# A change to a kernel

A Trainium2 kernel in raw Bass. Each change is traced through the code before it is run; then its result is given, and at the end why.

## The inputs

From the reference program:

~~~python
D_MODEL = 1024
BATCH = 1
SEQ = 256
DEPTH = 2
GRID_W = 64
CTX_LEN = 256
HEAD_DIM = 64
MIX_WIDTH = D_MODEL
A_HEADS = 6
A_KV = 2
A_WINDOW = 128
A_BLOCK = 128
B_HEADS = 4
B_KV = 2
B_BLOCK = 128
C_HEADS = 6
NA_KH = 8
NA_KW = 16
D_FF = 2816
ROPE_THETA = 10000.0
EPS = 1e-6
N_MOD = 9
NEG = -1e30
KV_WIDTHS = (A_KV, A_KV, B_KV, B_KV, C_HEADS, C_HEADS)
W_IN_COLS = MIX_WIDTH + sum(KV_WIDTHS) * HEAD_DIM
DEPTH_2 = 1
RWKV_HEADS = 8
RWKV_HEAD_DIM = 64
RWKV_DIM = RWKV_HEADS * RWKV_HEAD_DIM
RWKV_W_LORA = 64
RWKV_A_LORA = 64
RWKV_G_LORA = 128
RWKV_GN_EPS = 64e-5
MLA_HEADS = 8
MLA_Q_LORA = 256
MLA_KV_LORA = 128
MLA_NOPE_DIM = 64
MLA_ROPE_DIM = 32
MLA_V_DIM = 64
MLA_DIM = MLA_HEADS * MLA_V_DIM
ROPE_BASE = 10000.0
DIFF_HEADS = 4
DIFF_QK_DIM = 64
DIFF_V_DIM = 2 * DIFF_QK_DIM
DIFF_DIM = DIFF_HEADS * DIFF_V_DIM
REL_BUCKETS = 32
REL_MAX_DISTANCE = 128
CONV_WIDTH = 3
N_BRANCHES = 3
Q_BLOCK = 128
NORM_EPS = 1e-6
MLA_COLS = MLA_Q_LORA + MLA_KV_LORA + MLA_ROPE_DIM
def setup_inputs(seed=0):
    out = dict(first_inputs(seed))
    for name, value in second_inputs(seed + 1).items():
        if name != "x":
            out[name + "_2"] = value
    return out
def setup_inputs(seed=0):
    import zlib
    import numpy as np
    out = dict(_drawn_inputs(seed))
    spreads = {}
    factors = {'norm_ffn1': 8.0,
     'norm_mix': 8.0,
     'q_norm_glob': 8.0,
     'k_norm_glob': 8.0,
     'sink_win': 8.0,
     'rpb_nbr': 8.0,
     'norm_ffn2': 8.0,
     'b_gate_2': 2.699,
     'rwkv_w2_2': 38.654,
     'rwkv_a0_2': 5.447,
     'rwkv_k_k_2': 22.506,
     'rwkv_k_a_2': 3.374,
     'rwkv_ln_w_2': 16.006,
     'rwkv_ln_b_2': 36.051,
     'mla_q_norm_2': 8.0,
     'mla_kv_norm_2': 7.249,
     'diff_subln_2': 12.447,
     'ffn_conv_b_2': 13.861,
     'norm_ffn_2': 5.307}
    for name, (base, spread) in spreads.items():
        noise = np.random.default_rng([zlib.crc32(name.encode()), seed]).standard_normal(out[name].shape)
        drawn = base * np.exp(spread * noise) if base else spread * noise
        out[name] = jnp.asarray(drawn.astype(out[name].dtype))
    for name, factor in factors.items():
        out[name] = (out[name] * factor).astype(out[name].dtype)
    return out
~~~

## The kernel

This version passes the check below. Parts that the changes do not touch are left out, as marked.

~~~python
import numpy as np
import concourse.bass as bass
from concourse import mybir
from concourse.alu_op_type import AluOpType as ALU
F32 = mybir.dt.float32
F32R = mybir.dt.float32r
I32 = mybir.dt.int32
ACT = mybir.ActivationFunctionType
AX = mybir.AxisListType
P = 128
D = 1024
KC = D // P
S = 256
T = 2 * S
FF = 2816
FC = FF // P
L1 = 2
# ... lines 18 to 22 left out
NBR_ROWS = 4
NBR_COLS = 64
NBR_DR = 2 * NBR_ROWS - 1
RPB_W = 31
SKEW = 128
CH = 64
NCH = S // CH
RH = 8
MH = 8
MN, MR = 64, 32
DH = 4
NBUCKET = 32
# ... lines 35 to 42 left out
IN_TILES = [("q", 3), ("k", 1), ("q", 4), ("v", 1), ("q", 5), ("k", 2), ("v", 2), ("q", 6), ("k", 3), ("v", 3),
            ("q", 7), ("k", 4), ("v", 4), ("q", 0), ("k", 0), ("v", 0), ("q", 1), ("q", 2)]
# ... lines 45 to 74 left out
        self.at, self.n = {}, 0
    def add(self, name, width):
        self.at[name] = self.n
# ... lines 78 to 133 left out
CC = const_columns()
# ... lines 135 to 156 left out
    kc = np.arange(NBR_COLS)[None, :]
# ... lines 158 to 174 left out
def bucket_starts():
    n = np.arange(0, 256)
    nf = np.maximum(n, 1).astype(np.float32)
    large = 16 + (np.log(nf / np.float32(16)) / np.float32(np.log(8.0)) * 16).astype(np.int32)
    b = np.where(n < 16, n, np.minimum(large, NBUCKET - 1))
    return [int(n[b >= k][0]) for k in range(1, NBUCKET)]
# ... lines 181 to 196 left out
    at = L1 * ADA_PANELS * P * ADA_TILES * P
    g, j = 0, ADA_FIRST
    for p in out:
        p.offset, p.first, p.first_ada = at, g, j
# ... lines 201 to 205 left out
PHASES, STREAM_SIZE = phases()
PHASE = {p.name: p for p in PHASES}
# ... lines 208 to 222 left out
    kind, l = name if isinstance(name, tuple) else (name, 0)
# ... lines 224 to 226 left out
    if kind in ("up1", "up2"):
        f = "ffn" + kind[2]
        return np.concatenate([tiles(inp[f"w_{f}_gate"][l]), tiles(inp[f"w_{f}_up"][l])], 2)
    if kind in ("down1", "down2"):
# ... lines 231 to 307 left out
    small = np.concatenate([
        uq.reshape(P, -1), ukv.reshape(P, -1),
        np.concatenate([np.asarray(inp["rwkv_w2_2"][0]), np.asarray(inp["rwkv_a2_2"][0])], 0),
        np.asarray(inp["rwkv_g2_2"][0])], 1)
# ... lines 312 to 320 left out
SM_UQ, SM_UKV = 0, 2 * MH * P
SM_WA = SM_UKV + 2 * MH * MN
SM_G = SM_WA + 512
SM_N = SM_G + 512
class Engine:
    def __init__(self, nc, queue, name):
        self.q, self.sem, self.n, self.seen = queue, nc.alloc_semaphore(name), 0, {}
    def after(self, *marks):
        for m in marks:
            if m is None:
                continue
            if isinstance(m, list):
                self.after(*m)
                continue
            sem, value = m
            if self.seen.get(sem.name, 0) < value:
                self.q.wait_ge(sem, value)
                self.seen[sem.name] = value
    def do(self, instruction):
        self.n += 1
        instruction.then_inc(self.sem, 1)
        return (self.sem, self.n)
# ... lines 343 to 357 left out
class Stream:
    def __init__(self, nc, e, source, buffers):
        self.nc, self.e, self.source = nc, e, source
        self.raw, self.hi, self.lo = buffers
        self.s_raw = [nc.alloc_semaphore(f"panel_loaded_{i}") for i in range(2)]
        self.s_hi = nc.alloc_semaphore("weights_hi_done")
        self.s_lo = nc.alloc_semaphore("weights_lo_done")
        self.s_ada = nc.alloc_semaphore("ada_panel_multiplied")
        self.s_pe = nc.alloc_semaphore("panel_multiplied")
        self.s_ev = nc.alloc_semaphore("group_evacuated")
        self.groups = 0
        self.slot, self.there, self.before = {}, {}, {}
# ... lines 370 to 376 left out
        self.s_first = [nc.alloc_semaphore(f"first_ada_panel_loaded_{j}") for j in range(ADA_FIRST)]
        for kind in (self.slot, self.there, self.before):
            kind["ada"] = [None] * ADA_FIRST
        for ph in PHASES:
# ... lines 381 to 384 left out
    def load(self, kind, n, k, offset, tiles):
        sp, size = self.nc.sync, P * tiles * P
        slot = self.slot[kind][n.base]
        before = self.before[kind][n.base]
        if before is not None:
            values = [b[1] if b else None for b in self.before[kind]]
            sp.wait_ge(before[0], n.of(values))
        at = k.times(size).plus(offset)
        sp.dma_start(self.raw[slot][:, 0:tiles * P], self.source[bass.ds(at, size)].rearrange("(p n) -> p n", p=P))\
            .then_inc(self.s_raw[slot], 16)
    def load_first(self, j, dst):
# ... lines 396 to 402 stand in the diff
                    self.load("own", Count(ph.first + k.base, k.step, k.reg), k, ph.offset, ph.tiles)
                if k.base < ph.mod:
                    j = Count(ph.first_ada + k.base, k.step, k.reg)
                    self.load("ada", j, j, 0, ADA_TILES)
            lead = 2 if ph.mod in (0, ph.n) else ph.mod + 2
# ... lines 408 to 413 stand in the diff
                        panel(Count(lead + k, 2, i))
                for k in range(lead + 2 * loops, ph.n):
                    panel(Count(k))
    def panels_done(self, name):
        return PHASE[name].first + PHASE[name].n
    def split(self, ph, j):
        a, v = self.e.A.q, self.e.V.q
        s = Count(ph.first + j.base, j.step, j.reg)
        raw, to, n = self.raw[self.slot["own"][s.base]], s.base % 2, ph.tiles * P
        a.wait_ge(self.s_raw[self.slot["own"][s.base]], s.of(self.there["own"]))
        if not s.static() or s.base >= 2:
            a.wait_ge(self.s_pe, s.plus(-1))
        a.activation(self.hi[to][:, 0:n], raw[:, 0:n], ACT.Copy).then_inc(self.s_hi, 1)
        v.wait_ge(self.s_hi, s.plus(1))
        v.tensor_tensor(self.lo[to][:, 0:n], raw[:, 0:n], self.hi[to][:, 0:n].bitcast(F32),
                        ALU.subtract).then_inc(self.s_lo, 1)
    def split_piece(self, ph, k, piece):
        a, v = self.e.A, self.e.V
        g = ph.first + k
        slot, to, half = self.slot["own"][g], g % 2, ph.tiles * P // 2
        cols = slice(half * (piece // 2), half * (piece // 2) + half)
        if piece == 0:
            a.q.wait_ge(self.s_raw[slot], self.there["own"][g])
            if g >= 2:
                a.q.wait_ge(self.s_pe, g - 1)
            self.first_half = a.do(a.q.activation(self.hi[to][:, cols], self.raw[slot][:, cols], ACT.Copy))
        elif piece == 2:
            a.q.activation(self.hi[to][:, cols], self.raw[slot][:, cols], ACT.Copy).then_inc(self.s_hi, 1)
        else:
            if piece == 1:
                v.after(self.first_half)
            else:
                v.q.wait_ge(self.s_hi, g + 1)
            r = v.q.tensor_tensor(self.lo[to][:, cols], self.raw[slot][:, cols], self.hi[to][:, cols].bitcast(F32),
                                  ALU.subtract)
            if piece == 3:
                r.then_inc(self.s_lo, 1)
# ... lines 451 to 453 left out
    def split_hi(self, ph, k, i):
        a, g, cols = self.e.A, ph.first + k, self.quarter(ph, i)
        slot, to = self.slot["own"][g], g % 2
        if i == 0:
            a.q.wait_ge(self.s_raw[slot], self.there["own"][g])
            a.q.wait_ge(self.s_pe, g - 1)
# ... lines 460 to 465 left out
    def split_lo(self, ph, k, i):
        v, g, cols = self.e.V, ph.first + k, self.quarter(ph, i)
        slot, to = self.slot["own"][g], g % 2
# ... lines 469 to 472 left out
        r = v.q.tensor_tensor(self.lo[to][:, cols], self.raw[slot][:, cols], self.hi[to][:, cols].bitcast(F32),
# ... lines 474 to 480 stand in the diff
        pe = self.e.T.q
        n_groups = ph.n // ppg
        assert ph.n == n_groups * ppg
        g0 = self.groups
        def group(m):
            par = (g0 + m.base) % 2
            G = Count(g0 + m.base, m.step, m.reg)
# ... lines 488 to 499 left out
            for part in range(ppg):
# ... lines 501 to 511 left out
                pe.wait_ge(self.s_lo, panel.plus(1))
                if part == 0 and (not G.static() or G.base >= 2):
                    pe.wait_ge(self.s_ev, G.plus(-1))
                multiply(par, part, panel.base % 2).then_inc(self.s_pe, 1)
# ... lines 516 to 532 left out
        m = n_groups - 1
        done = Count(ph.first + ph.n)
# ... lines 535 to 540 stand in the diff
        if second:
            second(Count(m), (g0 + m) % 2)
            third(Count(m), (g0 + m) % 2)
# ... lines 544 to 546 left out
def build(nc, ins, out):
    class e:
        pass
    e.T = Engine(nc, nc.tensor, "pe_done")
    e.A = Engine(nc, nc.scalar, "act_done")
# ... lines 552 to 557 left out
    const = sb("const", [P, CC.kept])
# ... lines 559 to 583 left out
    def vcol(name, k=0, width=1):
        o = VC.at[name] + k
        return vec[:, o:o + width]
# ... lines 587 to 595 left out
    s_vec, s_const, s_tok = [nc.alloc_semaphore(n) for n in ("vectors_loaded", "constants_loaded", "tokens_loaded")]
    st = Stream(nc, e, ins["stream"], (raw, whi, wlo))
    ar = Arena()
    first_ada = [ar.new(f"first_ada{j}", [P, SLAB]) for j in range(ADA_FIRST)]
    sp = nc.sync
    sp.dma_start(vec[:, :], ins["vec"]).then_inc(s_vec, 16)
    for j in range(2):
        st.load_first(j, first_ada[j][:, :])
    sp.dma_start(h[:, :, :], ins["tokens"]).then_inc(s_tok, 16)
    sp.dma_start(const[:, :], ins["const"][:, 0:CC.kept]).then_inc(s_const, 16)
    for j in range(2, 6):
        st.load_first(j, first_ada[j][:, :])
# ... lines 608 to 614 stand in the diff
    skew = nc.dram_tensor("skew", [(NBR_COLS + 1) * rows * SKEW], F32, kind="Internal").ap()
    pool = e.G
# ... lines 617 to 621 left out
    for l in range(L1):
        for hh in range(6):
            o = (l * 6 + hh) * NBR_DR
            pool.q.dma_start(stage[o:o + NBR_DR, pad:pad + RPB_W],
                             ins["rpb"][l, hh, 7 - (NBR_ROWS - 1):7 + NBR_ROWS, :]).then_inc(s_rpb, 16)
# ... lines 627 to 641 left out
    s_row = nc.alloc_semaphore("mod_rows_copied")
    s_fold = nc.alloc_semaphore("mod_rows_folded")
    s_mod = nc.alloc_semaphore("mod_biased")
# ... lines 645 to 693 left out
    st.ada, st.ada_last = (lambda j, fold: ada_panel(j)), ada_last
# ... lines 695 to 711 left out
    s_sq = nc.alloc_semaphore("square_done")
    s_ss = nc.alloc_semaphore("square_added")
# ... lines 714 to 718 left out
        par = k.base % 2
        if not k.static() or k.base >= 2:
            act.q.wait_ge(s_ss, k.plus(-1))
        src = h[:, c, 0:n]
# ... lines 723 to 733 left out
    def last_squares(n, marks, count=None, weighted=None, then=None):
# ... lines 735 to 754 left out
    def norm_scale(n, twice=False, then=None):
# ... lines 756 to 783 left out
        marks = [None, None]
# ... lines 785 to 797 left out
    def norm(streams, coeff, then, twice=False, rd=None):
        rd = rd or norm_scale(streams * S, twice, then)
        scale_bank = [banks[5 if twice else 4], banks[5]]
        ph = PHASE[then] if then else None
# ... lines 802 to 808 stand in the diff
        def columns(c, s):
            return (slice(None), c, slice(s * S, s * S + S))
        def by_two(t):
            return t.rearrange("p (a t) -> p a t", a=2)
        def wide(t, g):
            return by_two(t[:, g[0][0], 0:T]) if streams == 2 else t[:, g[0][0]:g[1][0] + 1, 0:S]
# ... lines 815 to 821 stand in the diff
                    yield mark
                return
            factors = by_two(bank_pairs[2][:, :])[:, :, 0:S] if streams == 2 else \
# ... lines 825 to 835 left out
        def narrow_lo(g, par, done):
            for i, (c, s) in enumerate(g):
                dve.after(done[i])
                B = coeff(c, s)[1]
                src, high = sil[par][:, i * S:i * S + S], u_hi[columns(c, s)].bitcast(F32)
# ... lines 841 to 851 left out
        def wide_lo(g, par, done):
            dve.after(done[0])
# ... lines 854 to 863 stand in the diff
                before[0](*before[1:])
                free[1 - par] = ready[before[1][0][0]]
            before = (narrow_lo if slim else wide_lo, g, par, done)
# ... lines 867 to 878 left out
    def three(dst, w, x, start, stop):
        pe.q.matmul(dst, w[0], x[0], start=start, stop=False)
        pe.q.matmul(dst, w[0], x[1], start=False, stop=False)
        return pe.q.matmul(dst, w[1], x[0], start=False, stop=stop)
    def pair_products(par, slot, x, n, ready=None):
# ... lines 884 to 889 left out
        for kc in range(KC):
# ... lines 891 to 895 left out
    def tile_of(slot, t, width=P):
        return (whi[slot][:, t * P:t * P + width], wlo[slot][:, t * P:t * P + width])
    def chunk_of(pair, c, lo, hi):
        return (pair[0][:, c, lo:hi], pair[1][:, c, lo:hi])
    u = (u_hi, u_lo)
    s_sil = nc.alloc_semaphore("gate_activated")
    s_hh = nc.alloc_semaphore("hidden_hi_done")
    s_hl = nc.alloc_semaphore("hidden_lo_done")
    hidden_count = [0]
    far = Arena()
    hidden = [far.new(f"hidden_{n}", [P, FC, T], F32R) for n in ("hi", "lo")]
    far.at = 0
# ... lines 908 to 910 left out
    def finish_hidden(n, dst, sq0):
        def finish(m, par, G):
            k = Count(sq0 + m.base, m.step, m.reg)
            act.q.wait_ge(st.s_ev, G.plus(1))
            act.q.activation(dst[0][:, at(m), 0:n], prod[par][:, 0:n], ACT.Copy).then_inc(s_hh, 1)
            dve.q.wait_ge(s_hh, k.plus(1))
            dve.q.tensor_tensor(dst[1][:, at(m), 0:n], prod[par][:, 0:n],
                                dst[0][:, at(m), 0:n].bitcast(F32), ALU.subtract).then_inc(s_hl, 1)
        return finish
    def gate_up(name, n, ready, x, hidden):
        h0 = hidden_count[0]
        first = [ready]
        def multiply(par, part, slot):
            return pair_products(par, slot, x, n, first.pop() if first else None)
        def evacuate(m, par, G, done):
            k = Count(h0 + m.base, m.step, m.reg)
            act.q.wait_ge(st.s_pe, at(done))
# ... lines 928 to 931 left out
            if not k.static() or k.base >= 2:
# ... lines 933 to 939 stand in the diff
        root_table()
        pe.after((s_hl, hidden_count[0] - 1))
        def multiply(par, part, slot):
            for t in range(11):
                kc = part * 11 + t
# ... lines 945 to 949 left out
        def evacuate(m, par, G, done):
            dve.q.wait_ge(st.s_pe, at(done))
            k = Count(q0 + m.base, m.step, m.reg)
            weighted = vec[:, bass.ds(m.plus(VC.at[weight]), 1)] if weight else None
            if m.static() and m.base == KC - 1:
                marks = residual_parts(at(m), banks[2 * par], n, lambda s: gates(m, s), G)
                last_squares(n, marks, k, weighted, then)
                return
# ... lines 958 to 964 stand in the diff
            lo, hi = s * S, (s + 1) * S
            r = dve.q.scalar_tensor_tensor(out=h[:, m, lo:hi], in0=bank[:, lo:hi], scalar=gate(s),
                                           in1=h[:, m, lo:hi], op0=ALU.mult, op1=ALU.add)
        return r
    def residual_parts(m, bank, n, gate, G):
        marks = []
        for s in range(n // S):
            lo, hi = s * S, (s + 1) * S
# ... lines 973 to 987 left out
    top.at = arena_size - MAP_BYTES
    rel = top.new("rel_bias_map", [P, DH, 3 * P])
    dist = top.new("distance", [P, 3 * P])
    bucket = top.new("bucket_step", [P, 3 * P])
    steps = top.new("bucket_steps", [P, DH, NBUCKET])
    pcol = top.new("pos_col", [P, 2], I32)
    pcolf = top.new("pos_col_f", [P, 2])
    top.at = arena_size - MAP_BYTES
    prow = top.new("pos_row", [P, S], I32)
    def bias_map():
        s_pos = nc.alloc_semaphore("positions_loaded")
# ... lines 999 to 1005 stand in the diff
        z = pool.do(pool.q.tensor_tensor(steps[:, :, 1:NBUCKET], table[:, :, 1:NBUCKET], table[:, :, 0:NBUCKET - 1],
                                     ALU.subtract))
        for qt in range(2):
            w = (qt + 1) * P
            pool.after(z)
            z = pool.do(pool.q.tensor_scalar(dist[:, qt * P:qt * P + w], bucket[:, 0:w], pcolf[:, qt:qt + 1], -1.0,
                                             ALU.subtract, ALU.mult))
        pool.after(z)
# ... lines 1014 to 1020 stand in the diff
                                                 ALU.is_ge, ALU.mult))
                pool.after(z)
                z = pool.do(pool.q.tensor_tensor(rel[:, hh, :], rel[:, hh, :], bucket[:, :], ALU.add))
        return z
    first_scale = norm_scale(T)
    st.split(PHASES[0], Count(0))
    ada_panels_first(ADA_PART + 1, ADA_FIRST)
    ada_last(ADA_FIRST - 1)
    mod_scales(0, 0)
    for l in range(L1):
        last = l == L1 - 1
        ready = norm(2, mod_coeff(l, 0), ("up1", l)) if l else norm(2, mod_coeff(l, 0), None, rd=first_scale)
# ... lines 1033 to 1041 left out
        ready = norm(2, mod_coeff(l, 1), ("in", l))
# ... lines 1043 to 1050 left out
        tab = ar.new(f"tables{l}", [P, CC.at["causal"] - CC.kept])
# ... lines 1052 to 1062 left out
        s_tab = nc.alloc_semaphore(f"tables_loaded{l}")
        pool.q.dma_start(tab[:, :], ins["const"][:, CC.kept:CC.at["causal"]]).then_inc(s_tab, 16)
        tab_ready = (s_tab, 16)
        s_nbr = nc.alloc_semaphore(f"nbr_bias_loaded{l}")
# ... lines 1067 to 1071 left out
        for half in range(2):
            for hh in range(6):
# ... lines 1074 to 1077 left out
                pool.q.dma_start(dst, src).then_inc(s_nbr, 16)
                n_nbr += 16
        nbr_loaded = (s_nbr, n_nbr)
        if last:
            map_ready = bias_map()
# ... lines 1083 to 1090 left out
        in_first, out_first = PHASE[("in", l)].first, PHASE[("out", l)].first
# ... lines 1092 to 1094 left out
        def next_bank():
            j = jobs_done[0] % 2
            jobs_done[0] += 1
            pe.after(bank_free[j])
            return j, banks[6 + j]
        def q_cols(kind):
            return qn if kind == "q" else T
# ... lines 1102 to 1107 left out
        def in_tile(i):
            kind, c = IN_TILES[i]
            n, g = q_cols(kind), in_first + i // 2
            j, bank = next_bank()
            if i % 2 == 0:
# ... lines 1113 to 1120 stand in the diff
                elif kc == KC - 1:
# ... lines 1122 to 1135 stand in the diff
                    r = act.do(act.q.activation(v_feat[:, :], bank[:, :], ACT.Copy))
                elif (kind, c) in squares:
# ... lines 1138 to 1142 left out
                else:
                    r = act.do(act.q.activation(kT[:, c, :], bank[:, :], ACT.Copy))
# ... lines 1145 to 1151 stand in the diff
            pe.after(evacuated["v", c])
            for t in range(4):
# ... lines 1154 to 1156 left out
            def evacuate():
# ... lines 1158 to 1160 left out
            waiting.append(evacuate)
        def head_sums():
# ... lines 1163 to 1171 left out
            def evacuate():
# ... lines 1173 to 1187 left out
            waiting.append(evacuate)
        def key_norm():
# ... lines 1190 to 1199 left out
            waiting.append(evacuate)
        turned = {}
        def turn(kind, c):
# ... lines 1203 to 1216 left out
            waiting.append(evacuate)
# ... lines 1218 to 1224 left out
        def out_tile(i):
# ... lines 1226 to 1228 left out
            if i % 4 == 0:
                pe.q.wait_ge(st.s_lo, g + 1)
            step = 2 if qn == T else 4
            for k in range(4):
# ... lines 1233 to 1235 left out
                if k == 3 and i % 4 == 3:
                    r.then_inc(st.s_pe, 1)
# ... lines 1238 to 1247 left out
            def evacuate():
# ... lines 1249 to 1257 left out
            waiting.append(evacuate)
        waiting = []
        def flush():
# ... lines 1261 to 1267 stand in the diff
                    yield from v_turn(1)
                    for x in (("q", 3), ("k", 1), ("q", 4)):
# ... lines 1270 to 1289 left out
        ahead, all_heads_left = [0.0], [False]
# ... lines 1291 to 1302 left out
        marks = [dict() for _ in units]
# ... lines 1304 to 1434 left out
        for _ in work:
            pass
        streams = 1 if last else 2
        ready = norm(streams, mod_coeff(l, 2), ("up2", l))
# ... lines 1439 to 1452 left out
    def scaled_rows(gain, rd, chunks=range(KC)):
# ... lines 1454 to 1457 left out
    hidden_free = (st.s_pe, PHASE[("down2", L1 - 1)].first + 16)
    ready = norm(1, lambda c, s: (both_gains[:, c:c + 1], None), "rwkv_in", twice=True)
# ... lines 1460 to 1463 left out
    AR = ar.new("decayed_kk_r", [P, 4, NCH, 2, CH])
# ... lines 1465 to 1476 stand in the diff
    halves = [slice(0, 64), slice(64, 128)]
    def flat4(t):
        return t.rearrange("p c t -> p (c t)")
    mix = ar.new("mixed", [P, 14, S])
    dec = ar.new("decay", [P, 4, S])
    aa = ar.new("a", [P, 4, S])
    gg = ar.new("g", [P, 4, S])
    kk = ar.new("kk", [P, 4, S])
    bonus = ar.new("bonus", [P, 4, S])
    Pb = ar.new("decay_products", [P, 4, NCH, CH + 1])
# ... lines 1487 to 1489 left out
    TT = ar.new("inverse_t", [P, 4, S])
    St, W1, U = [t[:, 0:4 * CH].rearrange("p (c t) -> p c t", c=4) for t in (sil[0], prod[0], prod[1])]
# ... lines 1492 to 1498 stand in the diff
    roots = sb("token_roots", [P, 16])
# ... lines 1500 to 1505 left out
    trig = place("trig", [P, 4, S], trig_at)
# ... lines 1507 to 1513 stand in the diff
    dve.after(*zs)
# ... lines 1515 to 1518 left out
    s_side = nc.alloc_semaphore("side_panel_evacuated")
    mixed, side_at, side_quarters = {}, [0], [0]
# ... lines 1521 to 1527 left out
    def side_target(n, b):
        if n == 0:
            return banks[2 + b][:, 0:S]
        return banks[6 + n % 2][:, b * S:(b + 1) * S]
    def side_quarter(n, q):
        name, k = side_list[n]
        g = PHASE[name].first + k
        slot, b = g % 2, q // 2
        if q == 0:
# ... lines 1537 to 1545 stand in the diff
            else:
                r = three(side_target(n, b), tile_of(slot, b * KC + kc), chunk_of(u, kc, 0, S), kc == 0, kc == KC - 1)
        if q == 3:
            r.then_inc(st.s_pe, 1)
    def side_evac(n):
        name, k = side_list[n]
        act.q.wait_ge(st.s_pe, PHASE[name].first + k + 1)
# ... lines 1553 to 1568 left out
        if name == "diff_in":
# ... lines 1570 to 1572 left out
            else:
                dst, c = (qd, 2 * k) if k < 2 else (kd, 2 * k - 4)
# ... lines 1575 to 1610 left out
    def dense(quarters):
        for _ in range(quarters):
            next(side, None)
            side_quarters[0] += 1
# ... lines 1615 to 1618 left out
    R, K_, V_ = mix[:, 0:4, :], mix[:, 4:8, :], mix[:, 8:12, :]
    ang, turns, cos_t, sin_t = [trig[rp, i, :] for i in range(4)]
    def angles():
        dve.after(pr_ready)
        z = dve.do(dve.q.tensor_copy(ang, prow[rp, :]))
        act.after(z)
        dve.after(z)
        z = dve.do(dve.q.tensor_scalar(ang, ang, cst("inv_freq", 1)[rp], None, ALU.mult))
        dve.after(z)
        z = dve.do(dve.q.tensor_scalar(turns, ang, float(np.float32(1 / (2 * np.pi))), ROUND, ALU.mult, ALU.add))
        dve.after(z)
        z = dve.do(dve.q.tensor_scalar(turns, turns, ROUND, None, ALU.subtract))
        for part_of_turn in TWO_PI:
            dve.after(z)
            z = dve.do(dve.q.scalar_tensor_tensor(out=ang, in0=turns, scalar=-part_of_turn, in1=ang, op0=ALU.mult, op1=ALU.add))
        dve.after(z)
        pi = float(np.nextafter(np.float32(np.pi), np.float32(0)))
        z = dve.do(dve.q.tensor_scalar(ang, ang, pi, -pi, ALU.min, ALU.max))
        act.after(z)
        z = act.do(act.q.activation(cos_t, ang, ACT.Abs))
        dve.after(z)
        z = dve.do(dve.q.tensor_scalar(cos_t, cos_t, -1.0, float(np.pi / 2), ALU.mult, ALU.add))
        lv = vcol("lambda", 0, 4 * HD).rearrange("p (a b d) -> p a b d", a=2, b=2)
        t = dve.do(dve.q.tensor_tensor(lamt[:, :].rearrange("p (a d) -> p a d", a=2), lv[:, :, 0, :], lv[:, :, 1, :], ALU.mult))
        dve.after(t)
        lam_sums = dve.do(dve.q.tensor_reduce(out=lam[:, 0:2], in_=lamt[:, :].rearrange("p (a d) -> p a d", a=2), axis=AX.X,
                                              op=ALU.add))
        dve.do(dve.q.tensor_scalar(query_gain[:, :], vcol("mla_q_norm", 0, 2), MLA_SCALE, None, ALU.mult))
        act.after(z)
# ... lines 1648 to 1660 stand in the diff
        z = pe.q.matmul(banks[c][:, 0:S], wag[0:64, c * P:(c + 1) * P], mix[0:64, 12, :], start=True, stop=True)
    zdone = pe.do(z)
# ... lines 1663 to 1674 left out
    for c in range(4):
        z = pe.q.matmul(banks[c][:, 0:S], wag[:, 512 + c * P:512 + (c + 1) * P], mix[:, 13, :], start=True, stop=True)
    gdone = pe.do(z)
# ... lines 1678 to 1695 stand in the diff
        for c in range(4):
            for t in range(2):
# ... lines 1698 to 1719 left out
    z1 = dve.do(dve.q.memset(Pb[:, :, :, 0:1], 1.0))
    dve.after(z0, dc)
    for c in range(4):
# ... lines 1723 to 1728 stand in the diff
    for i in range(2):
        kkn = dve.do(dve.q.tensor_tensor(flat4(kk[:, :, :])[:, 512 * i:512 * i + 512], flat4(kk[:, :, :])[:, 512 * i:512 * i + 512],
# ... lines 1731 to 1734 left out
    dve.after(t)
    kp = dve.do(dve.q.scalar_tensor_tensor(out=flat4(K_), in0=flat4(vT[:, :, :]), scalar=1.0, in1=flat4(K_),
# ... lines 1737 to 1753 stand in the diff
                                              in1=K_[:, c, :], op0=ALU.mult, op1=ALU.mult))
    bonus_in = t
    for c in range(4):
        t1 = dve.do(dve.q.tensor_tensor(AR[:, c, :, 0, :], Pb[:, c, :, 0:CH], by_chunk(kk[:, :, :])[:, c], ALU.mult))
# ... lines 1758 to 1764 stand in the diff
    def both(fn):
        for c in range(4):
# ... lines 1767 to 1787 left out
    for i, src in enumerate((aa, mix)):
# ... lines 1789 to 1817 left out
    for i, (src, dst) in enumerate(((aa[:, :, :], betaT[:, :, :]), (K_, kapT), (V_, vT[:, :, :]))):
# ... lines 1819 to 1837 left out
        return pe.do(z)
# ... lines 1839 to 1844 stand in the diff
    dve.after(mt, e1)
    mask_done = masked(1)
    for j in range(2):
        rows8 = cst("ident64", CH).rearrange("p (o n) -> p o n", o=1).to_broadcast([P, 8, CH])
        level_added = dve.do(dve.q.tensor_tensor(v16(Tm[:, :, :])[:, 8 * j:8 * j + 8, :], rows8,
# ... lines 1850 to 1852 left out
    for n in range(1, 6):
# ... lines 1854 to 1858 left out
        mt_copied = act.do(act.q.activation(flat4(Xm[:, :, :])[:, 512:1024], banks[1][:, :], ACT.Copy))
# ... lines 1860 to 1866 left out
        tmt = products(4, Xm, lambda c, kk_, hp: part(TT, c, kk_, hp))
        dve.after(tmt)
        for t_, first_bank in ((Tm, 2), (TT, 4))[final:]:
            for j in range(2):
                cols = slice(512 * j, 512 * j + 512)
                level_added = dve.do(dve.q.tensor_tensor(flat4(t_[:, :, :])[:, cols], flat4(t_[:, :, :])[:, cols],
# ... lines 1873 to 1876 left out
    for o in (0, 2 * P):
        rel_ready = dve.do(dve.q.tensor_tensor(rel[:, :, o:o + P], rel[:, :, o:o + P],
                                               cst("causal").rearrange("p (o k) -> p o k", o=1).to_broadcast([P, DH, P]), ALU.add))
# ... lines 1880 to 1886 stand in the diff
    act.after(level_added)
# ... lines 1888 to 1921 left out
        z1 = dve.do(dve.q.tensor_tensor(krr[rp, 0, :], krr[rp, 0, :], cos_t, ALU.mult))
# ... lines 1923 to 2123 left out
        hh = uu[0]
# ... lines 2125 to 2131 left out
        hh, qt = uu
# ... lines 2133 to 2135 left out
        hh, qt = uu
# ... lines 2137 to 2139 left out
        hh, _ = uu
# ... lines 2141 to 2160 left out
        for hh in range(MH):
# ... lines 2162 to 2206 left out
        hh, qt = uu
# ... lines 2208 to 2211 left out
        hh, qt = uu
        return dve.do(dve.q.tensor_tensor(bank[:, qt * P:(qt + 1) * P], bank[:, qt * P:(qt + 1) * P], cst("causal"), ALU.add))
    def mla_pv(uu, pt, bank):
        hh, _ = uu
# ... lines 2216 to 2226 left out
    for i in range(len(diff_units)):
        next(diff_heads)
        if builder is None:
            if next(epilogue, "over") == "over":
# ... lines 2231 to 2237 stand in the diff
    tail = None
    for i in range(len(mla_units) + 3):
# ... lines 2240 to 2254 left out
    s_br = nc.alloc_semaphore("branch_merged")
# ... lines 2256 to 2264 left out
    s_gate = nc.alloc_semaphore("gate_activated_2")
    def branch_evac(m, par, G, done):
        c = m.base
        act.q.activation(by_branch[:, :, c, :], by_branch[:, :, c, :], ACT.Sigmoid).then_inc(s_gate, 1)
        dve.q.wait_ge(st.s_pe, at(done))
# ... lines 2270 to 2281 left out
    h0 = hidden_count[0]
# ... lines 2283 to 2285 left out
    def wo_evac(m, par, G, done):
        dve.q.wait_ge(st.s_pe, at(done))
# ... lines 2288 to 2298 left out
    ready = norm(1, lambda c, s: (vcol("norm_ffn_2", c), None), "up_2")
# ... lines 2300 to 2307 left out
    s_cu, s_cv, s_tap, s_cs, s_cp = [nc.alloc_semaphore(n) for n in (
        "conv_in_copied", "conv_last_tap", "conv_tap", "conv_gate_activated", "conv_product")]
    h0 = hidden_count[0]
# ... lines 2311 to 2314 left out
    def up_evac(m, par, G, done):
        act.q.wait_ge(st.s_pe, at(done))
# ... lines 2317 to 2333 left out
    def up_product(m, par):
# ... lines 2335 to 2338 left out
        if not m.static() or m.base >= 2:
            dve.q.wait_ge(s_hh, Count(h0 + m.base, m.step, m.reg).plus(-1))
        dve.q.tensor_tensor(prod[par][:, 0:S], sil[par][:, 0:S], cv[par][:, 1, :], ALU.mult).then_inc(s_cp, 1)
    def up_hidden(m, par):
        k = Count(h0 + m.base, m.step, m.reg)
        act.q.wait_ge(s_cp, m.plus(1))
        act.q.activation(hid2[0][:, at(m), :], prod[par][:, 0:S], ACT.Copy).then_inc(s_hh, 1)
# ... lines 2346 to 2352 stand in the diff
    def down2_multiply(par, part, slot):
        for t in range(11):
            kc = part * 11 + t
# ... lines 2356 to 2359 left out
    def down2_evac(m, par, G, done):
        dve.q.wait_ge(st.s_pe, at(done))
# ... lines 2362 to 2365 left out
            return
# ... lines 2367 to 2375 stand in the diff
        nc.sync.dma_start(out[:, 2 * i:2 * i + 2, :], h[:, 2 * i:2 * i + 2, 0:S]).then_inc(s_out, 16)
    nc.sync.wait_ge(s_out, 64)
_SHAPES = {}
def kernel(**inputs):
# ... lines 2380 to 2383 left out
    ins = {k[3:]: nc.dram_tensor(k, a.shape, mybir.dt.from_np(a.dtype), kind="ExternalInput").ap()
# ... lines 2385 to 2390 left out
~~~

## The check

Each version is built for the chip and then run in the instruction-level simulator with its race detector on. The run must end, and the outputs must be finite and agree with the reference within bounds. A version can fail by a data race, a semaphore race, a deadlock, NaN or inf, wrong values, a read of memory that it has not written, or a refusal by the build. The simulator fills memory that was never written with NaN and refuses most reads of bytes that still belong to an earlier tile. The race detector takes semaphore waits and drains, with what follows from them, as order. Queue order serves between TensorE's matmuls and transposes, except in the row-tile case below; on another engine it does not order a compute instruction's write after an earlier compute instruction's read, whatever the distance. It also counts as data races, when nothing orders them, two engines on one PSUM bank and 32-partition quadrant, reads included; two matmuls from different row tiles of one tiling mode into one bank and quadrant; and two Pool instructions in which different Q7 cores both read or both write the same 16 partitions, the cores being counted from each operand's start partition. A wait on an engine's compute instruction covers its earlier compute instructions. Most reads of SBUF or PSUM bytes last written under another tensor's name are refused, padding included.

## Change 1, to the kernel above

~~~diff
--- before.py
+++ after.py
@@ -396,7 +396,7 @@
         size = P * ADA_TILES * P
         self.nc.sync.dma_start(dst, self.source[j * size:(j + 1) * size].rearrange("(p n) -> p n", p=P))\
             .then_inc(self.s_first[j], 16)
-    def load_rest(self):
+    def load_rest(self, second_block):
         for ph in PHASES:
             def panel(k):
                 if ph is not PHASES[0] or not k.static() or k.base > 0:
@@ -408,6 +408,8 @@
             loops = (ph.n - lead) // 2 if ph.n >= 6 else 0
             for k in range(lead if loops else ph.n):
                 panel(Count(k))
+            if ph.name == "rwkv_in":
+                second_block()
             if loops:
                 with self.nc.sync.Fori(0, loops) as i:
                     for k in range(2):
@@ -474,7 +476,7 @@
                               ALU.subtract)
         if i == 3:
             r.then_inc(self.s_lo, 1)
-    def run(self, name, multiply, evacuate, finish=None, ppg=1, loop=True, second=None, third=None, early=False):
+    def run(self, name, multiply, evacuate, finish=None, ppg=1, loop=True, second=None, third=None, early=False, ahead=False):
         ph = PHASE[name]
         k = PHASES.index(ph)
         after = PHASES[k + 1] if k + 1 < len(PHASES) else None
@@ -535,6 +537,9 @@
         if second:
             second(Count(m - 1), (g0 + m - 1) % 2)
             third(Count(m - 1), (g0 + m - 1) % 2)
+        if ahead:
+            for piece in (0, 1, 2, 3):
+                self.split_piece(after, 1, piece)
         evacuate(Count(m), (g0 + m) % 2, Count(g0 + m), done)
         if ph.mod:
             self.ada_last(ph.first_ada + ph.mod - 1)
@@ -608,7 +613,6 @@
     st.load("own", Count(0), Count(0), PHASES[0].offset, PHASES[0].tiles)
     for j in range(6, ADA_FIRST):
         st.load_first(j, first_ada[j][:, :])
-    st.load_rest()
     loaded = [(s_vec, 16), (s_const, 16), (s_tok, 16)]
     s_rpb = nc.alloc_semaphore("rpb_moved")
     rows = L1 * 6 * NBR_DR
@@ -802,7 +806,7 @@
         dve.after(mods_ready[0])
         act.after(mods_ready[0])
         ready = [None] * KC
-        hi = [None, None]
+        free = [None, None]
         narrow = 1 if streams == 2 else 2
         groups = [[(c, s) for s in range(streams)] for c in range(narrow)]
         groups += [[(c, 0), (c, 1)] for c in range(1, KC)] if streams == 2 else [[(c, 0), (c + 1, 0)] for c in range(2, KC, 2)]
@@ -815,7 +819,7 @@
         def multiplied(g, par, slim):
             if slim:
                 for i, (c, s) in enumerate(g):
-                    dve.after(rd[1 if twice else s])
+                    dve.after(rd[1 if twice else s], free[par])
                     mark = dve.do(dve.q.scalar_tensor_tensor(
                         out=sil[par][:, i * S:i * S + S], in0=h[columns(c, s)], scalar=coeff(c, s)[0],
                         in1=scale_bank[s][:, 0:S], op0=ALU.mult, op1=ALU.mult))
@@ -854,10 +858,9 @@
             r = dve.do(dve.q.tensor_tensor(wide(u_lo, g), by_two(sil[par][:, :]), wide(u_hi, g).bitcast(F32), ALU.subtract))
             for c, s in g:
                 ready[c] = r
-        free = [None, None]
         before = None
         for x, g in enumerate(groups):
-            par, slim = x % 2, x < narrow
+            par, slim = x % 2, x < narrow or (streams == 2 and x % 3 == 0)
             marks = list(multiplied(g, par, slim))
             done = (narrow_hi if slim else wide_hi)(g, par, marks)
             if before:
@@ -933,7 +936,7 @@
                 dve.q.wait_ge(s_hh, k.plus(-1))
             dve.q.tensor_tensor(prod[par][:, 0:n], sil[par][:, 0:n], banks[2 * par + 1][:, 0:n],
                                 ALU.mult).then_inc(st.s_ev, 1)
-        st.run(name, multiply, evacuate, finish_hidden(n, hidden, h0), early=name != ("up1", 0))
+        st.run(name, multiply, evacuate, finish_hidden(n, hidden, h0), early=name != ("up1", 0), ahead=True)
         hidden_count[0] += FC
     def down(name, n, gates, hidden, then, weight=None):
         q0 = sq_count[0]
@@ -958,7 +961,7 @@
             residual(at(m), banks[2 * par], n, lambda s: gates(m, s)).then_inc(st.s_ev, 1)
             act.q.wait_ge(st.s_ev, G.plus(1))
             add_square(at(m), n, count=k, weighted=weighted)
-        st.run(name, multiply, evacuate, ppg=2)
+        st.run(name, multiply, evacuate, ppg=2, early=True)
         sq_count[0] += KC - 1
     def residual(m, bank, n, gate, off=0):
         for s in range(n // S):
@@ -999,7 +1002,7 @@
         pool.after(loaded, pool.last())
         pool.q.dma_start(prow[:, :], ins["pos_row"]).then_inc(s_pos, 16)
         pool.q.dma_start(pcol[:, :], ins["pos_col"]).then_inc(s_pos, 16)
-        pool.after((s_pos, 32))
+        pool.after((s_pos, 32), (st.s_pe, PHASE[("out", L1 - 1)].first + 2))
         table = vcol("rel_bias", 0, NBUCKET * DH).rearrange("p (h b) -> p h b", h=DH)
         pool.after(pool.do(pool.q.tensor_copy(bucket[:, 0:S], prow[:, :])))
         pool.after(pool.do(pool.q.tensor_copy(pcolf[:, :], pcol[:, :])))
@@ -1014,7 +1017,10 @@
         for hh in range(DH):
             pool.after(z)
             z = pool.do(pool.q.tensor_scalar(rel[:, hh, :], dist[:, :], 0.0, table[:, hh, 0:1], ALU.mult, ALU.add))
-        for b, start in enumerate(bucket_starts()):
+        return bias_steps(z, 0, 20)
+    def bias_steps(z, lo, hi):
+        for b in range(lo, hi):
+            start = bucket_starts()[b]
             for hh in range(DH):
                 pool.after(z)
                 z = pool.do(pool.q.tensor_scalar(bucket[:, :], dist[:, :], float(start), steps[:, hh, b + 1:b + 2],
@@ -1113,8 +1119,6 @@
                 pe.q.wait_ge(st.s_lo, g + 1)
             step = 2 if n == T else 4
             for kc in range(KC):
-                if i < 2:
-                    pe.after(ready[kc])
                 r = three(bank[:, 0:n], tile_of(g % 2, (i % 2) * KC + kc), chunk_of(u, kc, 0, n), kc == 0, kc == KC - 1)
                 if kc == KC - 1 and i % 2 == 1:
                     r.then_inc(st.s_pe, 1)
@@ -1122,14 +1126,31 @@
                     half_done = pe.do(r)
                 if kc == step - 1:
                     flush()
-                    if i % 2 == 0 and i > 0:
+                    if i % 2 == 0:
                         split_begin(*((PHASE[("in", l)], i // 2 + 1) if i + 2 < len(IN_TILES) else (PHASE[("out", l)], 0)))
                 if kc % step == step - 1:
                     split_next()
                     if n != T and i % 2 == 0:
                         split_next()
                     yield step * (0.69 if n == T else 0.36)
-            done = (st.s_pe, g + 1) if i % 2 else half_done
+            waiting.append(tile_out(kind, c, n, j, bank, (st.s_pe, g + 1) if i % 2 else half_done))
+        def first_tiles():
+            n = [q_cols(kind) for kind, _ in IN_TILES[0:2]]
+            places = [next_bank() for _ in n]
+            pe.q.wait_ge(st.s_lo, in_first + 1)
+            for kc in range(KC):
+                pe.after(ready[kc])
+                first = three(places[0][1][:, 0:n[0]], tile_of(in_first % 2, kc), chunk_of(u, kc, 0, n[0]), kc == 0, kc == KC - 1)
+                if kc == KC - 1:
+                    half_done = pe.do(first)
+                second = three(places[1][1][:, 0:n[1]], tile_of(in_first % 2, KC + kc), chunk_of(u, kc, 0, n[1]),
+                               kc == 0, kc == KC - 1)
+            second.then_inc(st.s_pe, 1)
+            yield KC * 0.69 * (n[0] + n[1]) / T
+            for i, done in enumerate((half_done, (st.s_pe, in_first + 1))):
+                waiting.append(tile_out(*IN_TILES[i], n[i], *places[i], done))
+            flush()
+        def tile_out(kind, c, n, j, bank, done):
             def evacuate():
                 act.after(done)
                 if kind == "v":
@@ -1145,7 +1166,7 @@
                 evacuated[kind, c] = bank_free[j] = r
                 if kind != "v" and 2 <= c and (kind, c) in (("k", 2), ("k", 3), ("k", 4), ("q", 5), ("q", 6), ("q", 7)):
                     prepared[kind, c] = r
-            waiting.append(evacuate)
+            return evacuate
         def v_turn(c):
             j, bank = next_bank()
             flush()
@@ -1261,7 +1282,8 @@
             while waiting:
                 waiting.pop(0)()
         def program():
-            for i, tile in enumerate(IN_TILES):
+            yield from first_tiles()
+            for i in range(2, len(IN_TILES)):
                 yield from in_tile(i)
                 if i == 4:
                     yield from head_sums()
@@ -1465,12 +1487,13 @@
     tab = ar.new("tables_2", [P, CC.n - CC.at["causal"]])
     tables[0], tables[1] = tab, CC.at["causal"]
     common_at = ar.at
-    def load(dst, src, *marks):
-        s = nc.alloc_semaphore("loaded_" + dst.name.split("_set")[0][:40])
-        pool.after(*marks)
-        pool.q.dma_start(dst, src).then_inc(s, 16)
-        return (s, 16)
-    tab2_ready = load(tab[:, :], ins["const"][:, CC.at["causal"]:CC.n], hidden_free)
+    s_tab2, s_wag, s_row_pos = [nc.alloc_semaphore(n) for n in ("tables_2_loaded", "w_a_g_loaded", "pos_row_loaded")]
+    tab2_ready, wag_ready, pr_ready = (s_tab2, 16), (s_wag, 16), (s_row_pos, 16)
+    def second_block_tables():
+        sp.wait_ge(*hidden_free)
+        sp.dma_start(prow[:, :], ins["pos_row"]).then_inc(s_row_pos, 16)
+        sp.dma_start(wag[:, :], ins["small"][:, SM_WA:SM_N]).then_inc(s_wag, 16)
+        sp.dma_start(tab[:, :], ins["const"][:, CC.at["causal"]:CC.n]).then_inc(s_tab2, 16)
     first = []
     def pair_multiply(par, part, slot):
         return pair_products(par, slot, u, S, first.pop() if first else None)
@@ -1492,7 +1515,6 @@
     assert ar.at <= arena_size - MAP_BYTES
     ar.at = CP_at
     wag = ar.new("w_a_g", [P, 1024])
-    wag_ready = load(wag[:, :], ins["small"][:, SM_WA:SM_N], hidden_free)
     shift = [nc.alloc_sbuf_tensor_at(f"shifted{i}", [P, S + 1], F32, offset=ARENA_AT + CP_at + 8192 + 2048 * i)
              for i in range(4)]
     spread = TT[:, :, :].rearrange("p c (x f) -> p (c x) f", f=HD)
@@ -1507,7 +1529,6 @@
     prow = place("pos_row_m", [P, S], prow_at, I32)
     assert ar.at <= prow_at and CP_at + 8192 + 2048 * 4 <= prow_at
     lamt, lam = [sb(n_, [P, w_]) for n_, w_ in (("lambda_products", 2 * HD), ("lambda", 4))]
-    pr_ready = load(prow[:, :], ins["pos_row"], hidden_free)
     rest_mu = sb("one_less_mu", [P, 14])
     zs = [dve.do(dve.q.memset(shift[i][:, 0:1], 0.0)) for i in range(4)]
     zs.append(dve.do(dve.q.tensor_scalar(rest_mu[:, :], vcol("mu", 0, 14), -1.0, 1.0, ALU.mult, ALU.add)))
@@ -1537,9 +1558,12 @@
             pe.q.wait_ge(st.s_lo, g + 1)
             if n >= 3:
                 pe.q.wait_ge(s_side, n - 1)
-        for kc in range(4 * (q % 2), 4 * (q % 2) + 4):
-            if n == 0 and b == 0:
+        if n == 0:
+            for kc in range(2 * q, 2 * q + 2):
                 pe.after(ready[kc])
+                for b in range(2):
+                    r = three(side_target(0, b), tile_of(slot, b * KC + kc), chunk_of(u, kc, 0, S), kc == 0, kc == KC - 1)
+        for kc in range(4 * (q % 2), 4 * (q % 2) + 4) if n else ():
             if name == "diff_in" and k >= 4:
                 w = (whi[slot][:, kc * 256:(kc + 1) * 256], wlo[slot][:, kc * 256:(kc + 1) * 256])
                 r = three(side_target(n, b), chunk_of(u, kc, b * P, b * P + P), w, kc == 0, kc == KC - 1)
@@ -1648,13 +1672,14 @@
         z1 = act.do(act.q.activation(cos_t, cos_t, ACT.Sin))
         z2 = act.do(act.q.activation(sin_t, ang, ACT.Sin))
         return z1, z2, lam_sums
+    trig_done = angles()
     for i in range(4):
         dense(2)
         x2 = scaled_rows("norm_final", [], range(2 * i, 2 * i + 2))
     dense(1)
     act.after(mixed[12], mixed[13])
+    m1 = act.do(act.q.activation(mix[:, 13, :], mix[:, 13, :], ACT.Sigmoid))
     m0 = act.do(act.q.activation(mix[0:64, 12, :], mix[0:64, 12, :], ACT.Tanh))
-    m1 = act.do(act.q.activation(mix[:, 13, :], mix[:, 13, :], ACT.Sigmoid))
     dense(2)
     pe.after(m0, mixed[12], wag_ready, (s_side, 1), x2[-1])
     for c in range(4):
@@ -1678,18 +1703,18 @@
     act.after(gdone)
     for c in range(4):
         gg_done = act.do(act.q.activation(gg[:, c, :], banks[c][:, 0:S], ACT.Copy))
+    dve.after(*[mixed[c] for c in range(4, 8)])
+    for c in range(4):
+        kk0 = dve.do(dve.q.tensor_scalar(kk[:, c, :], K_[:, c, :], vcol("k_k", c), None, ALU.mult))
     act.after(sg)
-    trig_done = angles()
     dc = act.do(act.q.activation(flat4(dec[:, :, :]), flat4(dec[:, :, :]), ACT.Exp, scale=-float(np.exp(-0.5))))
     act.after(trig_done[2])
     lam_exp = act.do(act.q.activation(lam[:, 0:2], lam[:, 0:2], ACT.Exp))
-    dense(2)
-    dve.after(*[mixed[c] for c in range(4, 8)])
-    for c in range(4):
-        kk0 = dve.do(dve.q.tensor_scalar(kk[:, c, :], K_[:, c, :], vcol("k_k", c), None, ALU.mult))
     act.after(kk0)
     sqk = act.do(act.q.activation(flat4(vT[:, :, :]), flat4(kk[:, :, :]), ACT.Square))
-    dense(2)
+    dense(4)
+    def by_chunk(t):
+        return t.rearrange("p c (k t) -> p c k t", k=NCH)
     def token_sums(src, mark, bank, cols):
         pe.after(mark)
         w = int(cols.shape[1])
@@ -1723,6 +1748,8 @@
         for k in range(NCH):
             scanned = dve.do(dve.q.tensor_tensor_scan(Pb[:, c, k, 1:CH + 1], dec[:, c, k * CH:(k + 1) * CH], W1[:, 0, :],
                                                       1.0, ALU.mult, ALU.add))
+    dve.after(scanned, z1)
+    pinv = [dve.do(dve.q.reciprocal(by_chunk(dec[:, :, :])[:, c, :, :], Pb[:, c, :, 1:CH + 1])) for c in range(2)]
     dense(3)
     kn = feature_spread(pairs_of, t, 4)
     dve.after(kn)
@@ -1737,17 +1764,15 @@
                                            op0=ALU.add, op1=ALU.mult))
     dve.after(kkn)
     bb = dve.do(dve.q.tensor_tensor(aa[:, :, :], kk[:, :, :], aa[:, :, :], ALU.mult))
-    dense(4)
-    def by_chunk(t):
-        return t.rearrange("p c (k t) -> p c k t", k=NCH)
-    dve.after(scanned, z1, bb)
-    pinv = []
+    dense(5)
+    dve.after(bb)
     for c in range(4):
-        pinv.append(dve.do(dve.q.reciprocal(by_chunk(dec[:, :, :])[:, c, :, :], Pb[:, c, :, 1:CH + 1])))
+        if c >= 2:
+            pinv.append(dve.do(dve.q.reciprocal(by_chunk(dec[:, :, :])[:, c, :, :], Pb[:, c, :, 1:CH + 1])))
         dve.after(pinv[c])
         beta = dve.do(dve.q.tensor_tensor(aa[:, c, :], aa[:, c, :], dec[:, c, :], ALU.mult))
         if c == 1:
-            dense(2)
+            dense(3)
     dve.after(kp, *[mixed[c] for c in range(4)])
     for c in range(4):
         t = dve.do(dve.q.scalar_tensor_tensor(out=bonus[:, c, :], in0=R[:, c, :], scalar=vcol("r_k", c),
@@ -1758,7 +1783,7 @@
         t2 = dve.do(dve.q.tensor_tensor(AR[:, c, :, 1, :], Pb[:, c, :, 1:CH + 1], by_chunk(R)[:, c], ALU.mult))
     dve.after(*pinv, bonus_in)
     kap = dve.do(dve.q.tensor_tensor(K_, K_, dec[:, :, :], ALU.mult))
-    dense(3)
+    dense(4)
     def bank16(b0, c, k, hp, w=CH):
         x = (c * NCH + k) * w
         return banks[b0 + x // 512][halves[hp], x % 512:x % 512 + w]
@@ -1839,6 +1864,8 @@
     mask_done = masked(0)
     dve.after(mask_done)
     e1 = dve.do(dve.q.tensor_tensor(v16(TT[:, :, :]), ident_rows, v16(Mm), ALU.subtract))
+    pool.after(e1)
+    map_ready = bias_steps(map_ready, 20, NBUCKET - 1)
     dense(2)
     pe.after(mask_done, trd)
     mt = products(4, Mm, lambda c, k, hp: cst("ident64", CH)[halves[hp], :])
@@ -1880,7 +1907,10 @@
     smalls_at = common_at + 8192
     smalls = place("uq_ukv", [P, SM_WA], smalls_at)
     assert smalls_at + 4 * SM_WA <= smalls_at + 14336
-    sm_ready = load(smalls[:, :], ins["small"][:, 0:SM_WA], tmt, mt_copied, level_added)
+    s_small = nc.alloc_semaphore("uq_ukv_loaded")
+    pool.after(tmt, mt_copied, level_added)
+    pool.q.dma_start(smalls[:, :], ins["small"][:, 0:SM_WA]).then_inc(s_small, 16)
+    sm_ready = (s_small, 16)
     dve.after(level_added)
     state = dve.do(dve.q.memset(St[:, :, :], 0.0))
     pe.after(level_added, state)
@@ -2231,7 +2261,7 @@
                 builder = mla_inputs()
         if builder is not None:
             next(builder, None)
-        dense(1 + i % 2)
+        dense(1 + i % 2 + (i < 2))
     mla_units = [(hh, qt) for hh in range(MH) for qt in range(2)]
     mla_heads = causal_attention("mla", mla_units, mla_score, mla_prepare, 1, mla_pv, mla_stat, mla_free,
                                  mla_probs, mla_probs_t, {}, last_of)
@@ -2346,7 +2376,7 @@
         dve.q.wait_ge(s_hh, k.plus(1))
         dve.q.tensor_tensor(hid2[1][:, at(m), :], prod[par][:, 0:S], hid2[0][:, at(m), :].bitcast(F32),
                             ALU.subtract).then_inc(s_hl, 1)
-    st.run("up_2", pair_multiply, up_evac, second=up_product, third=up_hidden, early=True)
+    st.run("up_2", pair_multiply, up_evac, second=up_product, third=up_hidden, early=True, ahead=True)
     hidden_count[0] += FC
     pe.after((s_hl, hidden_count[0] - 2))
     q0 = sq_count[0]
@@ -2367,9 +2397,10 @@
         act.q.wait_ge(st.s_ev, G.plus(1))
         add_square(at(m), S, count=k)
     root_table()
-    st.run("down_2", down2_multiply, down2_evac, ppg=2)
+    st.run("down_2", down2_multiply, down2_evac, ppg=2, early=True)
     sq_count[0] += KC - 1
     y = scaled_rows("norm_final_2", norm_scale(S)[0:1])
+    st.load_rest(second_block_tables)
     s_out = nc.alloc_semaphore("result_stored")
     for i in range(4):
         nc.sync.wait_ge(*y[2 * i + 1])
~~~

### Trace

1. Inventory, in diff order.
- `load_rest(second_block)`: the SP stream loads move to the end of `build`, with a callback placed before the `rwkv_in` loop.
- `run` gains `ahead`: panel 1 of the next phase is split (`raw`, `hi`, `lo`, `s_hi`, `s_lo`) before the last evacuation. The three down phases gain `early=True`.
- `norm`: `hi` is dropped, `free` moves up, and slim groups are x = 0, 3, 6 with two streams (`sil`, `u_hi`, `u_lo`, banks 4 and 5).
- `bias_map`: one more wait on `s_pe`; steps 0..19 are built there, 20..30 after `e1`.
- `first_tiles` interleaves two tiles over banks 6 and 7; `tile_out` holds the evacuation.
- `tab`, `wag` and `prow` loads move from Pool to SP, with three new semaphores.
- Side panel 0 interleaves banks 2 and 3.
- `angles()` moves earlier, Sigmoid and Tanh swap, `kk0` and two reciprocals move earlier, dense counts change.
- The `smalls` load is written out on Pool.

2. SP order. SP first issues vec, ada 0..1, tokens, const, ada 2..5, the first own panel and the rest of the ada panels. Then comes `load_rest`, then the stores. Python position does not matter to another queue as long as no SP instruction sits between. None is printed between. The callback's `prow`, `wag` and `tab` are looked up at call time, so `prow` means `pos_row_m`, the name that `angles` reads. SP order is unchanged for the stream itself.

3. Can `sp.wait_ge(*hidden_free)` stall the chip? It waits for `s_pe` at down2.first + 16. Down2 has 22 * 8 / 11 = 16 panels, all loaded before the `rwkv_in` phase begins. The callback comes after the leading static panels of `rwkv_in`, so its first panels are already issued and down2's last group can split ahead. PE reaches the value without anything SP issues later. No cycle.

4. What do the moved loads overwrite? They wait for PE's last read of `hidden`. ACT wrote `hidden` hi and DVE read it for lo before `s_hl`, which PE waited for, so those accesses are covered. Pool no longer stands in front: previously the loads came after the map on the same queue with its waits. The map sits at `arena_size - MAP_BYTES`, and `assert ar.at <= arena_size - MAP_BYTES` keeps `tab` below it. `prow_at` and `trig_at` are assigned in left-out lines; the printed assert only puts `wag` and `shift` below `prow_at`. Overlap with the map is not shown. Each load has its own semaphore with value 16, which matches the Trainium skill's DMA page: 16 means all the data landed.

5. `ahead`, for up to down. Let g = down.first + 1. ACT waits for `s_pe` g - 1, which is the last up panel multiplied. PE's last group needs `s_ev` G - 1, the evacuation of group m - 2, issued earlier. So ACT blocks briefly, not for ever. Piece 0 marks `first_half`, piece 1 on DVE waits for it, piece 2 raises `s_hi` and piece 3 waits for g + 1 and raises `s_lo`. DVE's overwrite of `lo` follows PE's read through ACT's wait. Exactly one increment of each per panel holds if `early` makes `run` skip panel 1 of its own phase; that body is left out. The pairing is consistent: each of up1, up2, up_2 has `ahead`, and each following down has `early`.

6. Ada panels share the raw slots. For a phase with ada, SP order ends up21, ada21, down0, perhaps ada, down1. Down1 needs ada21 multiplied, a PE job belonging to the up groups; the only thing after the split is `ada_last`. Nothing printed makes that PE job wait for it.

7. `norm` with two streams: groups are c = 0..7 with par = x % 2. At x = 3, `multiplied` writes `sil[1]`. Who read it last? Group 1: `narrow_lo` or `wide_lo` ran at x = 2 and set `free[1 - 0] = ready[1]`. The slim path now has `dve.after(rd[...], free[par])`, and the lo step reads `u_hi`, so ACT's read is covered too. At x = 6 `free[0]` is `ready[4]`. At x = 4, wide, `free[0]` is `ready[2]`. `done` is a list of two marks for the slim path, used as `done[i]`; at x = 3 `scale_bank[s]` is bank 4 then 5, right for s = 0, 1. The dropped `hi` has no printed use.

8. `first_tiles`: jobs 0 and 1 take banks 6 and 7. Each kc waits for `ready[kc]`, then runs three matmuls into each bank; start is only at kc 0. Separate banks keep the written bits apart. `half_done` is made at kc 7 of the first tile; the second's last matmul raises `s_pe` to in_first + 1. `tile_out(*IN_TILES[i], n[i], *places[i], done)` matches six parameters. `flush` sets `bank_free` before tile 2 asks for bank 6. At i = 2, `split_begin` takes panel 2, as before; i = 16 takes out panel 0.

9. Map. Pool now waits for two `out` panels. Neighbour loads precede `bias_map` on Pool, so the in and attention work gets them. Apart from the `tab` load, which precedes them, other Pool work needed by the heads is not printed. `bias_steps` chains every op by `pool.after(z)`; 0..20 and 20..31 cover the 31 starts. `map_ready` is renewed before the `rel_ready` lines. The bytes of `dist`, `bucket` and `steps` must live until then; they lie in the reserved map area.

10. Side 0: quarters cover kc 0-1, 2-3, 4-5, 6-7 for both b. The start flag is at kc 0, stop at kc 7, `s_pe` after q = 3 on the last matmul, b = 1. All `ready` marks are waited for.

11. Second block. `dve.after(scanned, z1)` precedes the reciprocals that overwrite `dec[0..1]`, so the scans' reads are ordered; c = 2, 3 follow later. `beta` waits for `pinv[c]` and, through `dve.after(bb)`, for `aa`. `by_chunk` is defined before use. Tanh is now later than Sigmoid, and PE's wait on `m0` covers `m1`. `kk0` needs `mixed[4..7]` two dense quarters sooner; the side order and hidden dense calls are left out, so the count cannot be formed. `act.after(kk0)` still precedes Square. `angles` waits for `pr_ready` and chains its marks; `lam` Exp still waits for `trig_done[2]`.

12. Weighing. No printed line shows a fault. The riskiest new access is the SP load of `prow`, `wag` and `tab` without Pool's order; `sp.wait_ge(*hidden_free)` closes it for the hidden bytes. The remaining doubts are placement of `trig` and `prow`, and the dense count before `kk0`. If one bites, a data race is the likeliest form. The forecast is a pass.

Verdict before the run: it passes the check (chance of passing: 66 in 100).

### Result

The version passed the check. It also gave the right result on a Trainium2 chip.

## Why change 1 passed

A near version was refused by the build:

~~~text
ValueError: I-7676: Engine Pool is invalid for TensorScalarPtr instruction. Must be DVE. A scalar_tensor_tensor runs only on the Vector engine (DVE), and the compiler refuses the program. Use nc.vector.scalar_tensor_tensor
  line 2413, in kernel: build(nc, ins, out)
  line 1086, in build: map_ready = bias_map()
  line 1026, in bias_map: z = pool.do(pool.q.scalar_tensor_tensor(out=rel[:, hh, :], in0=bucket[:, :], scalar=steps[:, hh, b + 1:b + 2],
~~~

From that version to this one (the hunks that bear on the fault; 2 others are left out):

~~~diff
--- before.py
+++ after.py
@@ -807,5 +807,5 @@
         act.after(mods_ready[0])
         ready = [None] * KC
-        hi = [None, None]
+        free = [None, None]
         narrow = 1 if streams == 2 else 2
         groups = [[(c, s) for s in range(streams)] for c in range(narrow)]
@@ -820,5 +820,5 @@
             if slim:
                 for i, (c, s) in enumerate(g):
-                    dve.after(rd[1 if twice else s])
+                    dve.after(rd[1 if twice else s], free[par])
                     mark = dve.do(dve.q.scalar_tensor_tensor(
                         out=sil[par][:, i * S:i * S + S], in0=h[columns(c, s)], scalar=coeff(c, s)[0],
@@ -859,5 +859,4 @@
             for c, s in g:
                 ready[c] = r
-        free = [None, None]
         before = None
         for x, g in enumerate(groups):
@@ -1019,11 +1018,14 @@
             pool.after(z)
             z = pool.do(pool.q.tensor_scalar(rel[:, hh, :], dist[:, :], 0.0, table[:, hh, 0:1], ALU.mult, ALU.add))
-        for b, start in enumerate(bucket_starts()):
-            pool.after(z)
-            reached = pool.do(pool.q.tensor_scalar(bucket[:, :], dist[:, :], float(start), None, ALU.is_ge))
-            pool.after(reached)
+        return bias_steps(z, 0, 20)
+    def bias_steps(z, lo, hi):
+        for b in range(lo, hi):
+            start = bucket_starts()[b]
             for hh in range(DH):
-                z = pool.do(pool.q.scalar_tensor_tensor(out=rel[:, hh, :], in0=bucket[:, :], scalar=steps[:, hh, b + 1:b + 2],
-                                                        in1=rel[:, hh, :], op0=ALU.mult, op1=ALU.add))
+                pool.after(z)
+                z = pool.do(pool.q.tensor_scalar(bucket[:, :], dist[:, :], float(start), steps[:, hh, b + 1:b + 2],
+                                                 ALU.is_ge, ALU.mult))
+                pool.after(z)
+                z = pool.do(pool.q.tensor_tensor(rel[:, hh, :], rel[:, hh, :], bucket[:, :], ALU.add))
         return z
     first_scale = norm_scale(T)
@@ -1862,4 +1865,6 @@
     dve.after(mask_done)
     e1 = dve.do(dve.q.tensor_tensor(v16(TT[:, :, :]), ident_rows, v16(Mm), ALU.subtract))
+    pool.after(e1)
+    map_ready = bias_steps(map_ready, 20, NBUCKET - 1)
     dense(2)
     pe.after(mask_done, trd)
~~~

The refused version used `pool.q.scalar_tensor_tensor` in the map's step loop. The message states the rule: that instruction runs only on the Vector engine. It comes from the message.

The version that passed keeps `pool.q.tensor_scalar(bucket[:, :], dist[:, :], float(start), steps[:, hh, b + 1:b + 2], ALU.is_ge, ALU.mult)` followed by `pool.q.tensor_tensor(rel[:, hh, :], rel[:, hh, :], bucket[:, :], ALU.add)`, the same pair as the kernel before the change. Change 1 only divides this loop into two calls.

The division holds because each operation waits with `pool.after(z)`, the second call starts from the returned `map_ready`, and 0 to 19 with 20 to 30 cover the 31 values of `bucket_starts()`. The second call rebinds `map_ready` before the printed additions to `rel`; the wait that uses it there is left out.

A second place that could break is the slim group at x = 3, which rewrites `sil[1]`. `dve.after(rd[1 if twice else s], free[par])` waits for `ready[1]`, the lo step of group 1. The near version lacked `free[par]` there, but the build stopped it, so what that omission does is not run.

The trace in hindsight. The forecast was right. Step 9 closes the divided map and step 7 the reuse of `sil`, but neither names the engine rule that refused the near version; step 9 counts and orders the Pool operations without asking whether each is legal on Pool.

Step 2 is right that no SP instruction is printed between the old and the new place of the call: the deleted `load` helper, which loaded `tab`, `wag` and `prow`, used Pool, and the stores, which use SP, come after `st.load_rest(second_block_tables)`, in the loop with `nc.sync.wait_ge(*y[2 * i + 1])`.

Steps 4, 5, 9 and 11 leaned on left-out lines. The pass settles their doubts for the simulator; the chip's result was right too.

To carry over. When a Pool loop is divided or rewritten, check that each instruction is one that Pool may run, that both ranges together cover the old one, and that the second part waits on the first part's last mark.
